# A change to a kernel

A Trainium2 kernel in raw Bass. Each change is traced through the code before it is run; then its result is given, and at the end why.

## The inputs

From the reference program:

~~~python
D_MODEL = 2048
BATCH = 1
SEQ = 256
DEPTH = 2
MIX = D_MODEL
D_MLA = MIX // 2
D_CONV = MIX - D_MLA
N_HEADS = 8
NOPE_DIM = 128
ROPE_DIM = 64
V_DIM = D_MLA // N_HEADS
QK_DIM = NOPE_DIM + ROPE_DIM
Q_LORA = 512
KV_LORA = 256
ROPE_THETA = 10000.0
Q_BLOCK = 128
CONV_K = 31
IN_COLS = Q_LORA + KV_LORA + ROPE_DIM + D_MLA + 2 * D_CONV + D_CONV
EPS = 1e-6
DEPTH_2 = 1
GRID_W = 64
D_MIX = D_MODEL
NH_A = 4
DH_A = D_MIX // 2 // NH_A
W_A = NH_A * DH_A
NH_B = 8
DH_B = (D_MIX - W_A) // NH_B
W_B = NH_B * DH_B
CHUNK = 64
WIN_ROWS_MAX = 8
WIN_COLS = 16
D_FF = ((8 * D_MODEL // 3 + 255) // 256) * 256
CONV_W = 3
N_MOD = 6
N_GATES = 4 * NH_A
IN_SIZES = (W_A, W_A, W_A, W_A, N_GATES, W_B, W_B, W_B)
IN_COLS_2 = sum(IN_SIZES)
IN_SPLITS = tuple(int(s) for s in np.cumsum(IN_SIZES)[:-1])
_drawn_inputs = setup_inputs
def setup_inputs(seed=0):
    out = dict(first_inputs(seed))
    for name, value in second_inputs(seed + 1).items():
        if name != "x":
            out[name + "_2"] = value
    return out
def setup_inputs(seed=0):
    import zlib
    import numpy as np
    out = dict(_drawn_inputs(seed))
    spreads = {}
    factors = {'ada_b': 2.794,
     'q_lat_g': 8.0,
     'kv_lat_g': 3.987,
     'q_norm_g': 8.0,
     'k_norm_g': 8.0,
     'glu_b': 8.0,
     'dw_b': 5.653,
     'conv_ln_g': 3.042,
     'conv_ln_b': 8.0,
     'b_pw': 5.612,
     'g_norm1_2': 8.0,
     'g_head_a_2': 45.2,
     'rpb_2': 8.0,
     'g_norm2_2': 8.0,
     'conv_b_2': 23.698,
     'g_final_2': 8.595}
    for name, (base, spread) in spreads.items():
        noise = np.random.default_rng([zlib.crc32(name.encode()), seed]).standard_normal(out[name].shape)
        drawn = base * np.exp(spread * noise) if base else spread * noise
        out[name] = __import__('jax').numpy.asarray(drawn.astype(out[name].dtype))
    for name, factor in factors.items():
        out[name] = (out[name] * factor).astype(out[name].dtype)
    return out
~~~

## The kernel

This version passes the check below. Parts that the changes do not touch are left out, as marked.

~~~python
from contextlib import ExitStack
import math
import concourse.bass as bass
from concourse import mybir
F32 = mybir.dt.float32
F32R = mybir.dt.float32r
I32 = mybir.dt.int32
ALU = mybir.AluOpType
ACT = mybir.ActivationFunctionType
AX_X = mybir.AxisListType.X
P = 128
T = 256
TT = T // P
DM = 2048
KT = DM // P
LAYERS = 2
# ... lines 17 to 20 left out
DC = 1024
CT = DC // P
TAPS = 31
NHA, DHA = 4, 256
# ... lines 25 to 34 left out
RAW, PARTS = 8, 4
# ... lines 36 to 72 left out
def program(nc, a, out):
    ctx = ExitStack()
    base = -(-nc.sbuf_base // 32) * 32
    with ctx:
# ... lines 77 to 97 left out
        ones, halves_of = ones_and_halves[:, 0:P], ones_and_halves[:, P:P + CB2]
# ... lines 99 to 121 left out
        g_qk = at("g_qk", W0 + 26, [P, LAYERS, 2, ROPE])
        rope_tab = at("rope_tab", W0 + 27, [P, 2, 4, TT, HALF])
        dwT = at("dwT", W0 + 29, [P, LAYERS, CT, TAPS])
# ... lines 125 to 137 left out
        UW = TAPS - 1 + T
# ... lines 139 to 147 left out
        dw_rows = at("dw_rows", W2, [TAPS, LAYERS, DC])
# ... lines 149 to 169 left out
        hA = at("hA", B1 + 16, [P, CT, T])
        kaT = at("kaT", B1 + 24, [P, CT, T])
        va_tok = at("va_tok", B1 + 32, [P, TT, DC])
# ... lines 173 to 177 left out
        g_T = at("g_T", 111, [4 * NHA, T])
        g_bias = at("g_bias", 80.25, [NHA, 4])
        i_row = at("i_row", 81, [NHA, 2, T])
        f_row = at("f_row", 83, [NHA, 2, T])
        l_row = at("l_row", 85, [NHA, 2, T])
        b_row = at("b_row", 87, [NHA, 2, T])
        one_row = at("one_row", 89, [NHA, T])
        m_row = at("m_row", 90, [NHA, 2, 2, T])
        sel = at("sel", 94, [NHA, NHA, P])
        a_col = at("a_col", 96, [P, 2, TT, NHA])
        decay = at("decay", 97, [P, 2, TT, T])
        floor_ = at("floor", 101, [P, 2, T])
        wts = at("wts", 103, [P, 2, TT, T])
        den = at("den", 107, [P, 2, T])
        htmp = at("htmp", 109, [P, 2, T])
# ... lines 193 to 197 left out
        banks_g = [[bank(f"gemm{p}{q}") for q in range(2)] for p in range(2)]
        stat = bank("stat")
        bankS, bankT, bankO = bank("bankS"), bank("bankT"), bank("bankO")
        ring3 = [bankS, bankT, bankO]
# ... lines 202 to 219 left out
        stat_ready = sem("stat_ready")
        stat_read = sem("stat_read")
# ... lines 222 to 255 left out
        mix_ready = sem("mix_ready")
        dve_step = sem("dve_step")
# ... lines 258 to 268 left out
        wts_ready = sem("wts_ready")
        num_ready = sem("num_ready")
        num_read = sem("num_read")
# ... lines 272 to 296 left out
        G = {}
        for l in range(LAYERS):
# ... lines 299 to 320 left out
        O_QB = O_G + 4 * NHA
# ... lines 322 to 328 left out
        G["mg"] = product("mg", w2, 1, 4 * NHA, full, 1, "s", h_hi, h_lo, plain(O_G))
        G["out2b"] = product("out2b", a["w_out_2"][0, DC:2 * DC], 8, CB, full[0:2], 8, "a", qbT, None, plain(0),
                             ada=(10, 16, 1))
        G["out2a"] = product("out2a", a["w_out_2"][0, 0:DC], 8, CB, full[0:2], 4, "a", hA_hi, hA_lo,
# ... lines 333 to 340 left out
        after = {id(g): n for g, n in zip(prods, prods[1:] + [None])}
# ... lines 342 to 350 left out
        for l in range(LAYERS):
            uses += ([f"norm{l}"] if l else []) + [f"lat_q{l}", f"lat_kv{l}", f"mod{2 + 3 * l}", f"mean{l}", f"var{l}",
                     f"mod{3 + 3 * l}"]
        uses += ["norm2", "mod8", "mod9", "cols"]
        uses += [u for h in range(NHA) for u in (f"den{h}_0", f"den{h}_1", f"hA{h}")]
        uses += ["norm3", "mod11", "norm4"]
        USE = {n: i for i, n in enumerate(uses)}
        def stat_write(pe, use):
            if USE[use]:
                pe.wait_ge(stat_read, USE[use])
        def stat_wait(e, use):
            e.wait_ge(stat_ready, USE[use] + 1)
        X_TR, PAR_TR, KR_TR, QK_TR, Y_TR = 0, 8, [11, 28], [12, 29], 45
        par_sources = []
        for l in range(LAYERS):
            par_sources.append([a[n][l] for n in ("ada_b", "norm_g", "q_lat_g", "kv_lat_g", "glu_b", "dw_b",
                                                  "conv_ln_g", "conv_ln_b", "b_pw")])
        par_sources.append([a["b_ada_2"][0], a["g_norm1_2"][0]])
        par_sources.append([a["g_head_a_2"][0], a["g_norm2_2"][0], a["g_final_2"], a["conv_b_2"][0], a["conv_w_2"][0, 0]])
        par_sources.append([a["conv_w_2"][0, 1], a["conv_w_2"][0, 2]]
                           + [a[n][l, 0:NOPE] for l in range(LAYERS) for n in ("q_norm_g", "k_norm_g")])
        n_const = sum(len(v) for v in par_sources) + 3 * LAYERS + 2
        def first_slot(slot):
# ... lines 374 to 379 stand in the diff
            return x[:, P - CB2:P - CB2 + KT].rearrange("p (j c) -> p c j", c=CB2)
        def rows_of(n):
            w, grp, _ = groups[n]
            return w[:, grp * GROUP:(grp + 1) * GROUP].rearrange("(k j) (c n) -> k c j n", j=AU, c=CB2)
        def none(i, k):
            pass
        def bodies(e, g, step):
            n = g.blocks // g.body
            if n > 1:
                with e.Fori(0, n) as i:
                    for k in range(g.body):
                        step(i, k)
            else:
                for k in range(g.body):
                    step(0, k)
        def ahead(e, g, prep, finish, beside=None):
            n = g.blocks // g.body
            follower = after[id(g)]
            def one(i, k, last):
                done = (lambda: finish(i, k)) if g.early else None
                if k + 1 < g.body:
                    prep(g, i, k + 1, (g, i, k), beside, done)
# ... lines 402 to 425 left out
        def half(g, k, q):
            if g.kind == "s":
                return banks_g[(g.b0 + k) % 2][0][0:g.cols, 0:T]
            cols = T if g.kind == "a" else g.cols
            return banks_g[(g.b0 + k) % 2][q][:, 0:cols]
# ... lines 431 to 438 left out
        def units_beside(before, u, units):
            if before is None:
                return range(0)
            g, _, k = before
# ... lines 443 to 455 left out
        def _(sp):
# ... lines 457 to 463 left out
            def load(g, i, k, before=None, _=None, __=None):
                if g is G["upa"] and before[0] is not g:
                    sp.wait_ge(hA_ready, NHA)
                for u, (k0, nk) in enumerate(g.units):
# ... lines 468 to 472 left out
                    dst = w_raw[:, fixed % RAW, 0:nk * g.cols].rearrange("p (k n) -> p k n", k=nk)
                    sp.dma_start(dst, src).then_inc(w_loaded[fixed % RAW], 16)
                    for m, j, row, f, _ in ada_pieces(before, u, len(g.units)):
                        if before[0] is G["upa"]:
                            wait_full(sp, G["out2a"], 1, G["out2a"].body - 1)
# ... lines 478 to 494 left out
        def _(pool):
            steps = [0]
            def link(ins):
                steps[0] += 1
                ins.then_inc(pool_step, 1)
                pool.wait_ge(pool_step, steps[0])
# ... lines 501 to 505 left out
            pool.memset(ones[:], 1.0).then_inc(ones_done, 1)
# ... lines 507 to 512 left out
            for l in range(LAYERS):
# ... lines 514 to 517 left out
                if l + 1 < LAYERS:
                    pool.wait_ge(gap_summed, l + 1)
                    pool.memset(acc_of(GAP_MOD[l + 1] + 1)[:], 0.0).then_inc(ada_zeroed, 1)
            wait_out(pool, G["outm", LAYERS - 1])
# ... lines 522 to 555 left out
            link(pool.affine_select(out=sel[:], in_=sel[:], compare_op=ALU.not_equal, fill=1.0, base=0,
                                    pattern=[[-1, NHA], [0, P]], channel_multiplier=1))
            pool.dma_start(g_bias[:], a["b_gates_2"][0].rearrange("(k r) -> r k", r=NHA),
# ... lines 559 to 563 left out
        def _(act):
            steps = [0]
            def link(ins):
                steps[0] += 1
                ins.then_inc(act_step, 1)
                act.wait_ge(act_step, steps[0])
            for n, v in enumerate((a["c"], a["c_2"])):
                act.dma_start(c_raw[:, n, :], v[0].rearrange("(k j) -> k j", j=AU).unsqueeze(1).to_broadcast(
# ... lines 572 to 581 left out
            for l in range(LAYERS):
# ... lines 583 to 588 left out
            def tr_copy(n, dst, gain=1.0):
                act.wait_ge(tr_ready, n + 1)
                sz = 1
                for d in dst.shape[1:]:
                    sz *= d
                src = ring3[n % 3][0:dst.shape[0], 0:sz]
                if len(dst.shape) == 3:
                    src = src.rearrange("p (a b) -> p a b", b=dst.shape[2])
                act.activation(dst, src, ACT.Copy, scale=gain).then_inc(tr_read, 1)
# ... lines 598 to 614 left out
            def halves(g, dst, func, bias_of=None, view=lambda x: x, beside=None):
                def finish(i, k):
                    wait_full(act, g, i, k)
                    for q in range(2):
                        kw = {} if bias_of is None else {"bias": bias_of(i, k, q)}
                        freed(act.activation(dst(i, k, q), view(half(g, k, q)), func, **kw), g, k)
                ahead(act, g, prep, finish, beside)
            def narrow(g, dst):
                def finish(i, k):
                    wait_full(act, g, i, k)
                    for q in range(2):
                        cols = slice(q * P, (q + 1) * P)
                        freed(act.activation(dst[:, cols], half(g, k, 0)[:, cols], ACT.Copy), g, k)
                ahead(act, g, prep, finish)
            def norm_root(r, buf):
# ... lines 630 to 634 left out
                act.activation(rstd[:, 0, :], stat[:, 0:T], ACT.Sqrt, scale=1.0 / DM,
                               bias=eps_t[:]).then_inc(stat_read, 1)
# ... lines 637 to 653 left out
            def attention(at_, lg, pt):
                def stage(_, s):
# ... lines 656 to 665 left out
                    if 0 <= h < NH:
                        n = NH * at_ + h
                        act.wait_ge(pt_ready, n + 1)
                        act.activation(pt[:, n % 2], bankT[:].rearrange("p (t q) -> p t q", t=TT),
# ... lines 670 to 683 left out
            for l in range(LAYERS):
# ... lines 685 to 687 left out
                def full_copy(_, v, l=l):
# ... lines 689 to 708 left out
                for s, (use, n) in enumerate(((f"lat_q{l}", QLORA), (f"lat_kv{l}", KVLORA))):
                    stat_wait(act, use)
                    ins = act.activation(rstd[:, s, :], stat[:, 0:T], ACT.Sqrt, scale=1.0 / n, bias=eps_t[:])
                    ins.then_inc(stat_read, 1)
# ... lines 713 to 727 left out
                act.wait_ge(stat_read, USE[f"mean{l}"] + 1)
# ... lines 729 to 732 left out
                def channel_norm(_, n, l=l, p0=p0):
                    if n == VAR_STEP + 1:
                        stat_wait(act, f"var{l}")
                        act.activation(rstd[:, 0, :], stat[:, 0:T], ACT.Sqrt, scale=1.0 / DC,
                                       bias=eps_t[:]).then_inc(stat_read, 1)
# ... lines 738 to 746 left out
                act.activation(k_tok[:, :, :, NOPE:QK], krope[:].unsqueeze(2).to_broadcast([P, TT, NH, ROPE]),
# ... lines 748 to 767 left out
                for b in range(16):
                    dst = (qnT, knT, qrT, krT)[b // 4]
                    c = PQ + 2 * l + b // 4
                    tr_copy(QK_TR[l] + b, dst[0:(P, ROPE)[b // 8], 2 * (b % 4):2 * (b % 4) + 2, :],
                            par[:, c:c + 1] if b < 8 else 1.0)
                attend = attention(l, logit, probT)
                def attend_and_split(_, s, l=l, attend=attend):
# ... lines 775 to 781 left out
                ahead(act, G["outcb", l], prep, none, lambda _, s: attend_and_split(_, s + HALF_STEPS))
# ... lines 783 to 792 left out
            halves(G["va"], lambda i, k, q: va_tok[:, q, bass.ds(i * (2 * CB) + k * CB, CB)], ACT.Copy)
            halves(G["oa"], lambda i, k, q: tile_of(oaT, i, k, q, 2), ACT.Sigmoid)
            narrow(G["mg"], g_T)
            def mlstm(_, s):
                if s == 0:
                    act.wait_ge(rows_ready, 1)
                    act.wait_ge(gate_bias_loaded, 16)
                    for d in range(2):
                        act.activation(i_row[:, d, :], bankT[0:NHA, d * T:(d + 1) * T], ACT.Identity,
                                       bias=g_bias[:, 2 * d:2 * d + 1])
                        ins = act.activation(f_row[:, d, :], bankS[0:NHA, d * T:(d + 1) * T], ACT.Identity,
# ... lines 804 to 808 left out
                elif s == MLSTM_FIRST:
                    stat_wait(act, "cols")
                    act.activation(a_col[:].rearrange("p d t h -> p (d t h)"), stat[:, 0:4 * NHA], ACT.Copy).then_inc(stat_read, 1)
                    act.wait_ge(stat_read, USE["cols"] + 1)
                h, d = divmod(s - MLSTM_FIRST, 3)
                if 0 <= h < NHA and d < 2:
# ... lines 815 to 818 left out
                    act.activation(floor_[:, d, :], bankT[:, T:2 * T], ACT.Exp, scale=-1.0).then_inc(decay_done, 1)
# ... lines 820 to 825 left out
            def head_square(h):
                act.wait_ge(hA_done, h + 1)
                act.activation(hA_sq[:], hA[:, 2 * h:2 * h + 2, :], ACT.Square).then_inc(hA_squared, 1)
            def head_root(h):
                stat_wait(act, f"hA{h}")
                act.activation(hstd[:, h % 2, :], stat[:, 0:T], ACT.Sqrt, scale=1.0 / DHA,
                               bias=eps_t[:]).then_inc(stat_read, 1)
            def head_high(h):
                act.wait_ge(hA_ready, h + 1)
                split_hi(hA[:, 2 * h:2 * h + 2, :], hA_hi[:, 2 * h:2 * h + 2, :])
            ahead(act, G["out2b"], prep, none, mlstm)
            head_high(NHA - 2)
            head_root(NHA - 1)
            head_high(NHA - 1)
            squares(G["out2a"], 3)
# ... lines 841 to 857 left out
        def _(dve):
            steps = [0]
            def link(ins):
                steps[0] += 1
                ins.then_inc(dve_step, 1)
                dve.wait_ge(dve_step, steps[0])
# ... lines 864 to 866 left out
            def ada_add(n, j, m, fixed, rounds):
# ... lines 868 to 870 left out
                dve.scalar_tensor_tensor(out=acc, in0=(ada_late if n == 11 else ada_raw)[:, slot, :],
                                         scalar=c_act[:, 0 if n < 6 else 1, bass.ds(m, 1)],
                                         in1=acc, op0=ALU.mult, op1=ALU.add).then_inc(ada_used, 1)
            def mod_out(n):
                stat_wait(dve, f"mod{n}")
                b = groups[n][2]
                ins = dve.tensor_tensor(by_half(mod[:, n, :]), summed_halves(stat), by_half(par[:, b:b + KT]), ALU.add)
                ins.then_inc(stat_read, 1)
                dve.wait_ge(stat_read, USE[f"mod{n}"] + 1)
            def ada_start(n):
                for j in range(AU):
# ... lines 882 to 886 left out
                    dve.scalar_tensor_tensor(out=acc, in0=first_slot(slot)[:, 0, :], scalar=c_act[:, 0, j:j + 1],
                                             in1=acc, op0=ALU.mult, op1=ALU.add).then_inc(ada_used, 1)
# ... lines 889 to 912 left out
            def norm_root(r):
                dve.wait_ge(stat_read, USE[f"norm{r}"] + 1)
                link(dve.reciprocal(rstd[:, 0, :], rstd[:, 0, :]))
            def norm(r, buf, gain, scale, shift):
                if r:
                    norm_root(r)
                if r in GAP_MOD:
                    dve.wait_ge(gap_summed, r)
                    b = groups[GAP_MOD[r]][2]
                    link(dve.tensor_tensor(by_half(mod[:, GAP_MOD[r], :]), summed_halves(bankO), by_half(par[:, b:b + KT]), ALU.add))
                if scale is not None:
                    link(dve.scalar_tensor_tensor(out=gainA[:], in0=mod[:, scale, :], scalar=1.0,
                                                  in1=par[:, gain:gain + KT], op0=ALU.add, op1=ALU.mult))
# ... lines 926 to 928 left out
                for t in range(KT + 2):
                    if t < KT:
                        dve.scalar_tensor_tensor(out=buf[:, t, :], in0=xT[:, t, :], scalar=per_tile[:, t:t + 1],
                                                 in1=rstd[:, 0, :], op0=ALU.mult, op1=ALU.mult).then_inc(t_ready, 1)
# ... lines 933 to 938 left out
            def attention(at_, lg, scale_of, mask_of, finish):
                def stage(_, s):
                    h = s
                    if h < NH:
# ... lines 943 to 945 left out
                        scores = bankS[:].rearrange("p (t k) -> p t k", t=TT)
                        for ts, scale in scale_of(h):
                            ins = dve.scalar_tensor_tensor(out=lg[:, b, ts, :], in0=scores[:, ts, :], scalar=scale,
                                                           in1=mask_of(h)[:, ts, :], op0=ALU.mult, op1=ALU.add)
                        link(ins)
                        link(dve.reduce_max(negmax[:, b, :], lg[:, b], AX_X))
                        dve.tensor_scalar(negmax[:, b, :], negmax[:, b, :], -1.0, None, ALU.mult).then_inc(max_ready, 1)
                    h = s - 2
                    if 0 <= h < NH:
# ... lines 955 to 958 left out
                        for t in range(TT):
                            ins = dve.tensor_scalar(lg[:, b, t, :], lg[:, b, t, :], rsums[:, b, t:t + 1], None, ALU.mult)
                        ins.then_inc(p_ready, 1)
                    h = s - 5
                    if 0 <= h < NH:
                        dve.wait_ge(o_ready, NH * at_ + h + 1)
                        finish(h, bankO[:, 0:T]).then_inc(o_read, 1)
                return stage
            splits = [0]
            def split_lo(src, hi, lo):
                splits[0] += 1
                dve.wait_ge(mix_hi_done, splits[0])
                dve.tensor_tensor(lo, src, hi.bitcast(F32), ALU.subtract).then_inc(mix_ready, 1)
            def residual(g, n, first=0, r=None):
                if r is not None:
                    dve.memset(sq_of[r][:, 1:3], 0.0).then_inc(sq_summed, 1)
                def finish(i, k):
                    if r is not None:
                        total = sq_of[r][:, 2]
                        dve.wait_ge(sq_ready, i * (2 * g.body) + (KT * r + 2 * k))
                        dve.wait_ge(sq_summed, i * g.body + (9 * (r - 1) + k + 1))
                        dve.tensor_tensor(total, total, sq_of[r][:, (k + 1) % 2], ALU.add).then_inc(sq_summed, 1)
                    wait_full(dve, g, i, k)
                    for q in range(2):
                        x = tile_of(xT, i, k, q, g.body, first)
                        ins = dve.scalar_tensor_tensor(out=x, in0=half(g, k, q), scalar=col_of(mod[:, n, :], i, k, q, g.body, first),
                                                       in1=x, op0=ALU.mult, op1=ALU.add)
# ... lines 986 to 995 left out
            for t in range(TT):
                ins = dve.tensor_scalar(wrap[:, 0, t, :], inv_freq[:], pos_f[:, t:t + 1], None, ALU.mult)
            link(ins)
            turns, ang = wrap[:, 1], wrap[:, 0]
            link(dve.tensor_scalar(turns, ang, 0.5 / math.pi, ROUND, ALU.mult, ALU.add))
            link(dve.tensor_scalar(turns, turns, ROUND, None, ALU.subtract))
            for part in TWO_PI:
                link(dve.scalar_tensor_tensor(out=ang, in0=turns, scalar=-part, in1=ang, op0=ALU.mult, op1=ALU.add))
            link(dve.tensor_scalar(ang, ang, PI_IN, -PI_IN, ALU.min, ALU.max))
            link(dve.tensor_scalar(cosT[:], ang, 0.5 * math.pi, None, ALU.add))
            link(dve.tensor_scalar(turns, cosT[:], PI_IN, -2.0 * math.pi, ALU.is_gt, ALU.mult))
# ... lines 1007 to 1016 left out
            for l in range(LAYERS):
# ... lines 1018 to 1022 left out
                def value_of_u(i, k, g, l=l, p0=p0):
# ... lines 1024 to 1028 left out
                    for q in range(2):
                        dst = u_pad[:, bass.ds(i * 2 + q + first, 1), TAPS - 1:UW].rearrange("p a b -> p (a b)")
                        ins = dve.scalar_tensor_tensor(out=dst, in0=half(g, k, q),
                                                       scalar=par[:, bass.ds(i * 2 + p0 + 70 + q + first, 1)],
                                                       in1=sig[:, q, :], op0=ALU.add, op1=ALU.mult)
                        freed(ins, g, k)
                through(G["ua", l], lambda i, k: value_of_u(i, k, G["ua", l]))
                dve.wait_ge(stat_read, USE[f"lat_kv{l}"] + 1)
                link(dve.reciprocal(rstd[:], rstd[:]))
                for j in range(6):
                    ins = dve.scalar_tensor_tensor(out=lat[:, j, :], in0=lat[:, j, :], scalar=par[:, p0 + 64 + j:p0 + 65 + j],
                                                   in1=rstd[:, 0 if j < 4 else 1, :], op0=ALU.mult, op1=ALU.mult)
                ins.then_inc(lat_ready, 1)
                through(G["ub", l], lambda i, k: value_of_u(i, k, G["ub", l]))
                def convolve(steps, l=l, p0=p0):
                    for n in steps:
                        pair, k = divmod(n, TAPS)
                        for c in range(2):
# ... lines 1047 to 1049 left out
                            if k == 0:
                                ins = dve.tensor_scalar(acc, src, w, par[:, p0 + 86 + ch:p0 + 87 + ch], ALU.mult, ALU.add)
                            else:
                                dve.wait_ge(conv_tap, CT * TAPS * l + 2 * (n - 1) + c + 1)
                                ins = dve.scalar_tensor_tensor(out=acc, in0=src, scalar=w, in1=acc,
                                                               op0=ALU.mult, op1=ALU.add)
# ... lines 1056 to 1059 left out
                through(G["gate", l], none, lambda _, v: convolve(range(2 * v, 2 * v + 2)))
                mod_out(3 * l + 2)
                through(G["cgate", l], none, lambda _, v: convolve(range(split + 6 * v, min(split + 6 * v + 6, conv_steps))))
# ... lines 1063 to 1065 left out
                mean = stat[:, 0:T].unsqueeze(1).to_broadcast([P, CT, T])
                dve.scalar_tensor_tensor(out=conv[:], in0=mean, scalar=-1.0 / DC, in1=conv[:], op0=ALU.mult,
                                         op1=ALU.add).then_inc(stat_read, 1)
                def rope_tables(l=l):
                    dve.wait_ge(rope_done, 1)
                    for n in range(2):
                        for j, (angle, c) in enumerate(((cosT, 0), (sinT, 1), (cosT, 1), (sinT, 0))):
                            gain = g_qk[:, l, n, c * HALF:(c + 1) * HALF].unsqueeze(1).to_broadcast([P, TT, HALF])
                            ins = dve.tensor_tensor(rope_tab[:, n, j], angle[:], gain, ALU.mult)
                    link(ins)
                def rotate(x1, x2, tabs, tmp):
                    for j, u in enumerate((x1, x2, x2, x1)):
                        ins = dve.tensor_tensor(tmp[j], u, tabs[j], ALU.mult)
# ... lines 1079 to 1081 left out
                def k_rotate(l=l):
# ... lines 1083 to 1085 left out
                    dve.tensor_tensor(ss[:, 0, :].rearrange("p (t h) -> p t h", t=TT),
                                      ss[:, 0, :].rearrange("p (t h) -> p t h", t=TT),
                                      ss_rope[:].unsqueeze(2).to_broadcast([P, TT, NH]), ALU.add).then_inc(qk_ss, 1)
                def k_scale(l=l):
# ... lines 1090 to 1092 left out
                    for t in range(TT):
                        for h in range(NH):
                            ins = dve.tensor_scalar(k_tok[:, t, h, :], k_tok[:, t, h, :],
                                                    ss[:, 0, t * NH + h:t * NH + h + 1], None, ALU.mult)
                    ins.then_inc(qk_ready, 1)
                def q_rotate(l=l):
                    wait_out(dve, G["q", l])
                    dve.wait_ge(q_squared, G["q", l].body * (l + 1))
                    rotate(q_tok[:, :, :, NOPE:NOPE + HALF], q_tok[:, :, :, NOPE + HALF:QK],
                           [rope_tab[:, 0, j].unsqueeze(2).to_broadcast([P, TT, NH, HALF]) for j in range(4)],
                           [ropet[:, j] for j in range(4)]).then_inc(qk_ready, 1)
                def q_root(l=l):
                    dve.wait_ge(qk_std, 2 * l + 2)
                    link(dve.reciprocal(ss[:, 1, :], ss[:, 1, :]))
                    link(dve.tensor_scalar(ss[:, 1, :], ss[:, 1, :], QK ** -0.5, None, ALU.mult))
                def channel_norm(_, n, l=l):
                    if n == VAR_STEP + 2:
                        dve.wait_ge(stat_read, USE[f"var{l}"] + 1)
                        link(dve.reciprocal(rstd[:, 0, :], rstd[:, 0, :]))
                        for c in (0, 4):
                            dve.tensor_tensor(conv[:, c:c + 4, :], conv[:, c:c + 4, :],
                                              rstd[:, 0:1, :].to_broadcast([P, 4, T]), ALU.mult).then_inc(ln_scaled, 1)
# ... lines 1115 to 1119 left out
                def pw_out(i, k, g=g, p0=p0):
                    wait_full(dve, g, i, k)
                    for q in range(2):
                        c = 2 * k + q
                        freed(dve.scalar_tensor_tensor(out=cgate[:, c, :], in0=half(g, k, q),
                                                       scalar=par[:, p0 + 110 + c:p0 + 111 + c], in1=cgate[:, c, :],
                                                       op0=ALU.add, op1=ALU.mult), g, k)
# ... lines 1127 to 1132 left out
                attend = attention(l, logit, lambda h: [(slice(t, t + 1), ss[:, 1, t * NH + h:t * NH + h + 1]) for t in range(TT)],
                                   lambda h: causal[:],
                                   lambda h, o: dve.tensor_tensor(gate[:, h, :], o, gate[:, h, :], ALU.mult))
                def attend_and_split(_, s, attend=attend):
# ... lines 1137 to 1141 left out
                through(G["outcb", l], residual(G["outcb", l], 3 * l + 2, DM // 2 // P),
                        lambda _, s: attend_and_split(_, s + HALF_STEPS))
# ... lines 1144 to 1154 left out
            def attend_and_sum(_, s, attend=attend):
                attend(_, s)
# ... lines 1157 to 1165 left out
            pairT = lambda x: x.rearrange("p (s t) -> p s t", s=TT)
            def gate_rows():
                dve.wait_ge(soft_ready, 1)
                dve.wait_ge(sel_done, 1)
                link(dve.scalar_tensor_tensor(out=f_row[:], in0=f_row[:], scalar=0.0, in1=l_row[:],
                                              op0=ALU.min, op1=ALU.subtract))
                for d in range(2):
                    ins = dve.tensor_tensor_scan(way[d](b_row[:, d, :]), one_row[:], way[d](f_row[:, d, :]), 0.0,
                                                 ALU.mult, ALU.add)
                link(ins)
                link(dve.tensor_tensor(i_row[:], i_row[:], b_row[:], ALU.subtract))
                for d in range(2):
                    ins = dve.tensor_tensor_scan(way[d](m_row[:, d, 0, :]), one_row[:], way[d](i_row[:, d, :]), -3e38,
                                                 ALU.mult, ALU.max)
                link(ins)
                link(dve.tensor_tensor(m_row[:, :, 1, :], m_row[:, :, 0, :], b_row[:], ALU.add))
                dve.tensor_scalar(m_row[:, :, 0, :], m_row[:, :, 0, :], -1.0, None, ALU.mult).then_inc(rows_done, 1)
            def head_decay(n):
                dve.wait_ge(row_bcast, n + 1)
                dve.tensor_tensor(decay[:, n % 2], bankT[:, 0:T].unsqueeze(1).to_broadcast([P, TT, T]),
                                  (lower, causal)[n % 2][:], ALU.add).then_inc(decay_in, 1)
            def head_weights(n):
                d = n % 2
                dve.wait_ge(decay_done, n + 1)
                dve.scalar_tensor_tensor(out=wts[:, d], in0=pairT(bankS[:]), scalar=DHA ** -0.5, in1=decay[:, d],
                                         op0=ALU.mult, op1=ALU.mult).then_inc(wts_ready, 1)
# ... lines 1192 to 1206 stand in the diff
                    dve.wait_ge(hA_done, h + 1)
            def mlstm(_, s):
                if s == 1:
                    gate_rows()
                h, step = divmod(s - MLSTM_FIRST, 3)
                if 0 <= h <= NHA:
                    if step == 0:
                        if h:
                            head_output(2 * h - 2)
                            head_output(2 * h - 1)
                        if h < NHA:
                            head_decay(2 * h)
                        if h >= 3:
                            head_low(h - 3)
                        if h >= 2:
                            head_norm(h - 2)
                    elif h < NHA and step == 1:
                        head_decay(2 * h + 1)
                        head_weights(2 * h)
                    elif h < NHA:
                        head_weights(2 * h + 1)
            def head_norm(h):
                dve.wait_ge(stat_read, USE[f"hA{h}"] + 1)
                link(dve.reciprocal(hstd[:, h % 2, :], hstd[:, h % 2, :]))
                for c in (2 * h, 2 * h + 1):
                    ins = dve.scalar_tensor_tensor(out=hA[:, c, :], in0=hA[:, c, :], scalar=par[:, PB + c:PB + c + 1],
                                                   in1=hstd[:, h % 2, :], op0=ALU.mult, op1=ALU.mult)
                link(ins)
                dve.tensor_tensor(hA[:, 2 * h:2 * h + 2, :], hA[:, 2 * h:2 * h + 2, :], oaT[:, 2 * h:2 * h + 2, :],
                                  ALU.mult).then_inc(hA_ready, 1)
            def head_low(h):
                split_lo(hA[:, 2 * h:2 * h + 2, :], hA_hi[:, 2 * h:2 * h + 2, :], hA_lo[:, 2 * h:2 * h + 2, :])
# ... lines 1239 to 1241 left out
            head_low(NHA - 2)
            head_norm(NHA - 1)
            head_low(NHA - 1)
            through(G["out2a"], residual(G["out2a"], 8, r=3))
            norm(3, scr2, PB + 8, 10, 9)
            def glu_dve(i, k, g, i0):
                wait_full(dve, g, i, k)
                for q in range(2):
                    if k == 0:
                        src, acc = half(g, k, q), glu[:, q, :]
                        w = [par[:, bass.ds(i * 2 + 2 * i0 + first + q, 1)] for first in (PB + 84, PC, PC + FT)]
                        dve.tensor_scalar(acc, src, w[1], None, ALU.mult).then_inc(glu_tap, 1)
                        dve.wait_ge(glu_tap, i * 4 + (4 * i0 + 2 * q + 1))
                        dve.scalar_tensor_tensor(out=acc[:, 1:T], in0=src[:, 0:T - 1], scalar=w[0], in1=acc[:, 1:T],
                                                 op0=ALU.mult, op1=ALU.add).then_inc(glu_tap, 1)
                        dve.wait_ge(glu_tap, i * 4 + (4 * i0 + 2 * q + 2))
                        ins = dve.scalar_tensor_tensor(out=acc[:, 0:T - 1], in0=src[:, 1:T], scalar=w[2],
                                                       in1=acc[:, 0:T - 1], op0=ALU.mult, op1=ALU.add)
                        freed(ins, g, k)
                    else:
                        dve.wait_ge(glu_out, i * 2 + (2 * i0 + q + 1))
                        ins = dve.tensor_tensor(glu[:, q, :], glu[:, q, :], half(g, k, q), ALU.mult)
# ... lines 1264 to 1276 left out
        def _(pe):
            def multiply(g, beside=None, ready=None, by_tile=False):
                def step(i, k):
                    b = g.b0 + k
                    if b >= 2:
                        pe.wait_ge(g_free[b % 2], i * g.body + 2 * (b // 2))
                    for u, (k0, nk) in enumerate(g.units):
                        n, fixed = g.unit(i, k, u)
                        tiles = by_tile and k == 0
                        if ready is not None and k == 0 and not by_tile:
                            pe.wait_ge(ready[0], ready[1](k0 + nk))
                        if g.native:
                            wait_loaded(pe, g, i, k, u)
                            slots = [w_raw[:, fixed % RAW]]
                        else:
                            pe.wait_ge(w_split, n + 1 - g.unsplit)
                            slots = [w_hi[:, fixed % PARTS], w_lo[:, fixed % PARTS]]
                        ws = [w[:, 0:nk * g.cols].rearrange("p (k n) -> p k n", k=nk) for w in slots]
                        qs, ts = range(1 if g.kind == "s" else 2), range(nk)
                        order = [(q, t) for t in ts for q in qs] if tiles else [(q, t) for q in qs for t in ts]
                        for q, t in order:
                            if tiles and q == 0:
                                pe.wait_ge(ready[0], ready[1](k0 + t + 1))
                            kt = k0 + t
                            if g.kind == "s":
                                pick = lambda w, x: (w[:, t, :], x[:, kt, :])
                            elif g.kind == "a":
                                pick = lambda w, x: (w[:, t, q * P:(q + 1) * P], x[:, kt, :])
                            else:
                                pick = lambda w, x: (x[:, kt, q * P:(q + 1) * P], w[:, t, :])
                            parts = [(ws[0], g.hi)] if g.native else [(ws[0], g.hi), (ws[0], g.lo), (ws[1], g.hi)]
                            for j, (w, x) in enumerate(parts):
                                left, right = pick(w, x)
                                last = pe.matmul(half(g, k, q), left, right, start=(kt == 0 and j == 0),
                                                 stop=(u == len(g.units) - 1 and t == nk - 1 and j == len(parts) - 1))
                        last.then_inc(w_used, 1)
                        if beside is not None:
                            beside(i, k * len(g.units) + u)
                bodies(pe, g, step)
            def summed(use, tiles, cols=T):
                stat_write(pe, use)
                for n, x in enumerate(tiles):
                    last = pe.matmul(stat[:, 0:cols], ones[:], x, start=(n == 0), stop=(n == len(tiles) - 1))
                last.then_inc(stat_ready, 1)
            def reduce_mod(n):
                pe.wait_ge(ada_used, AU * (n + 1))
                stat_write(pe, f"mod{n}")
                acc = acc_of(n)
                n_acc = acc.shape[1] // AC
                for t in reversed(range(AC_T)):
                    for j in range(n_acc):
                        last = pe.matmul(stat[:, CB2 * t:CB2 * t + P], acc[:, j * AC + t * P:j * AC + (t + 1) * P],
                                         ones_and_halves[:, CB2:], start=(j == 0), stop=(j == n_acc - 1))
                last.then_inc(stat_ready, 1)
            def norm_first(buf):
                stat_write(pe, "norm0")
                for t in range(KT):
                    pe.wait_ge(sq_ready, t + 1)
                    last = pe.matmul(stat[:, 0:T], ones[:], buf[:, t, :], start=(t == 0), stop=(t == KT - 1))
                last.then_inc(stat_ready, 1)
            def norm(r):
                acc = acc_of(GAP_MOD[r]) if r in GAP_MOD else None
                def mod_tiles(ts):
                    for t in ts:
                        last = pe.matmul(bankO[:, CB2 * t:CB2 * t + P], acc[:, t * P:(t + 1) * P], ones_and_halves[:, CB2:],
                                         start=True, stop=True)
                    return last
                stat_write(pe, f"norm{r}")
                pe.wait_ge(sq_summed, 9 * r)
                for q in range(2):
                    pe.matmul(stat[:, 0:T], ones[:], sq_of[r][:, 2, q, :], start=(q == 0), stop=False)
# ... lines 1348 to 1350 left out
                for q in range(2):
                    pe.wait_ge(sq_ready, KT * (r + 1) - 1 + q)
                    last = pe.matmul(stat[:, 0:T], ones[:], sq_of[r][:, 1, q, :], start=False, stop=(q == 1))
                last.then_inc(stat_ready, 1)
# ... lines 1355 to 1360 left out
            def attention(at_, scores, v_of, lg, pt, skip=False):
                def stage(_, s):
# ... lines 1363 to 1367 left out
                    if 0 <= h < NH:
# ... lines 1369 to 1372 left out
                        for kt in range(TT):
                            q0 = kt * P if skip else 0
                            last = pe.matmul(bankO[:, q0:T], v_of(h, kt), pt[:, n % 2, kt, q0:T],
# ... lines 1376 to 1378 left out
                    if 0 <= h < NH:
# ... lines 1380 to 1383 left out
                        for kt in range(TT):
                            for t in range(kt if skip else 0, TT):
                                last = pe.transpose(bankT[:, kt * T + t * P:kt * T + (t + 1) * P],
# ... lines 1387 to 1392 left out
            for b in range(8):
                dst = tr_bank(X_TR + b)
                for j in range(2):
                    for t in range(TT):
                        kt = 2 * b + j
                        last = pe.transpose(dst[:, j * T + t * P:j * T + (t + 1) * P], x_tok[:, t, kt * P:(kt + 1) * P], ident[:])
# ... lines 1399 to 1401 left out
            for b, ss_ in enumerate(((0, 1, 2), (3, 4))):
                dst = tr_bank(PAR_TR + b)
                c = 0
                for s in ss_:
                    n = sum(v.shape[0] for v in par_sources[s]) // P
                    last = pe.transpose(dst[:, c:c + n], par_rows[0:n, s, :], ident[0:n, 0:n])
                    c += n
                last.then_inc(tr_ready, 1)
            dst = tr_bank(PAR_TR + 2)
            for l in range(LAYERS):
                for c in range(CT):
                    j = (l * CT + c) * TAPS
                    last = pe.matmul(dst[:, j:j + TAPS], dw_rows[:, l, c * P:(c + 1) * P], ident[0:TAPS, 0:TAPS],
# ... lines 1415 to 1419 left out
            for l in range(LAYERS):
                if l:
                    norm(l)
                multiply(G["lat", l], ready=(h_ready, lambda t: KT * l + t), by_tile=True)
                multiply(G["krope", l])
                multiply(G["ua", l])
                wait_out(pe, G["krope", l])
                dst = tr_bank(KR_TR[l])
                for t in range(TT):
                    last = pe.transpose(dst[:, t * ROPE:(t + 1) * ROPE], kropeT[:, t * P:(t + 1) * P], ident[0:ROPE, 0:ROPE])
                last.then_inc(tr_ready, 1)
                pe.wait_ge(lat_squared, l + 1)
                summed(f"lat_q{l}", [lat_sq[:, j, :] for j in range(4)])
                summed(f"lat_kv{l}", [lat_sq[:, j, :] for j in (4, 5)])
                multiply(G["ub", l])
                reduce_mod(3 * l + 2)
                multiply(G["gate", l])
                pe.wait_ge(h_full_ready, l + 1)
                def mean(pair, l=l):
                    if pair == 0:
                        stat_write(pe, f"mean{l}")
                    pe.wait_ge(conv_tap, CT * TAPS * l + 2 * TAPS * (pair + 1))
                    for c in (2 * pair, 2 * pair + 1):
                        last = pe.matmul(stat[:, 0:T], ones[:], conv[:, c, :], start=(c == 0), stop=(c == CT - 1))
                    if pair == CT // 2 - 1:
                        last.then_inc(stat_ready, 1)
                multiply(G["cgate", l], lambda _, n: mean(MEAN_STEPS.index(n)) if n in MEAN_STEPS else None)
                pe.wait_ge(lat_ready, l + 1)
                multiply(G["kv", l])
                def variance(_, n):
                    if n == LAST_MEAN_STEP:
                        mean(CT // 2 - 1)
                    if n == VAR_STEP:
                        pe.wait_ge(ln_squared, l + 1)
                        summed(f"var{l}", [ln_sq[:, c, :] for c in range(CT)])
                multiply(G["q", l], variance)
                multiply(G["pw", l], ready=(un_ready, lambda t: CT * l + t))
                wait_out(pe, G["q", l])
                for b in range(16):
                    if b in (4, 8):
                        pe.wait_ge(qk_ready, 2 * l + b // 4)
                    dst = tr_bank(QK_TR[l] + b)
                    c0, c1 = ((0, NOPE), (NOPE, QK))[b // 8]
                    for j in range(2):
                        for t in range(TT):
                            last = pe.transpose(dst[0:c1 - c0, j * T + t * P:j * T + (t + 1) * P],
# ... lines 1466 to 1468 left out
                def scores(h):
                    for t in range(TT):
                        keys = (t + 1) * P
                        o = bankS[:, t * T:t * T + keys]
# ... lines 1473 to 1479 left out
                multiply(G["outca", l], attend)
                reduce_mod(3 * l + 3)
                multiply(G["outcb", l], lambda _, s: attend(_, s + HALF_STEPS))
                multiply(G["outm", l], ready=(mix_ready, lambda t: 2 * l + t // 4))
            norm(2)
            multiply(G["qb"], ready=(h_ready, lambda t: KT * 2 + t), by_tile=True)
            multiply(G["kb"])
            multiply(G["vb"])
            wait_out(pe, G["vb"])
            def scores2(h):
                for t in range(TT):
                    last = pe.matmul(bankS[:, t * T:(t + 1) * T], qbT[:, h, t * P:(t + 1) * P], kbT[:, h, :],
                                     start=True, stop=True)
                return last
            attend = attention(2, scores2, lambda h, kt: vb_tok[:, kt, h * P:(h + 1) * P], logit2, probT2)
            def attend_and_sum(_, s, attend=attend):
                attend(_, s)
                if s == MOD_STEP:
                    reduce_mod(8)
            multiply(G["qa"], attend_and_sum)
            multiply(G["ka"])
            multiply(G["va"])
# ... lines 1502 to 1507 stand in the diff
            def mlstm(_, s):
                if s == 0:
                    for kind, dst in enumerate((bankT, bankS)):
                        for d in range(2):
                            c = 2 * NHA * d + NHA * kind
                            last = pe.matmul(dst[0:NHA, d * T:(d + 1) * T], ident[0:4 * NHA, c:c + NHA], g_T[:],
                                             start=True, stop=True)
                    last.then_inc(rows_ready, 1)
                elif s == MLSTM_FIRST:
                    pe.wait_ge(rows_done, 1)
                    pe.wait_ge(sel_done, 1)
                    stat_write(pe, "cols")
                    for d in range(2):
                        for t in range(TT):
                            j = (d * TT + t) * NHA
                            last = pe.matmul(stat[:, j:j + NHA], i_row[:, d, t * P:(t + 1) * P], ident[0:NHA, 0:NHA],
                                             start=True, stop=True)
                    last.then_inc(stat_ready, 1)
                h, step = divmod(s - MLSTM_FIRST, 3)
                if not 0 <= h < NHA:
# ... lines 1528 to 1533 stand in the diff
                            last = pe.matmul(bankS[:, t * T:(t + 1) * T], kaT[:, 2 * h + j, t * P:(t + 1) * P],
                                             qaT[:, 2 * h + j, :], start=(j == 0), stop=(j == 1))
                if step < 2:
                    n = 2 * h + step
                    if n:
                        pe.wait_ge(decay_done, n)
                    pe.matmul(bankT[:], sel[:, h, :], m_row[:, step].rearrange("p a t -> p (a t)"),
                              start=True, stop=True).then_inc(row_bcast, 1)
                    if step == 1 and h:
# ... lines 1543 to 1564 stand in the diff
            multiply(G["upb"])
            pe.wait_ge(G_ready, FT)
            multiply(G["down"])
            norm(4)
            for b in range(8):
                dst = tr_bank(Y_TR + b)
                for j in range(4):
                    kt = 4 * (b % 4) + j
                    if b < 4:
                        pe.wait_ge(t_ready, KT * 4 + kt + 1)
                    last = pe.transpose(dst[:, j * P:(j + 1) * P], fin[:, kt, (b // 4) * P:(b // 4 + 1) * P], ident[:])
                last.then_inc(tr_ready, 1)
_INS = ["x", "c", "positions", "ada_w", "ada_b", "norm_g", "w_in", "q_lat_g", "w_q_up", "kv_lat_g", "w_kv_up",
        "q_norm_g", "k_norm_g", "glu_b", "dw_w", "dw_b", "conv_ln_g", "conv_ln_b", "w_pw", "b_pw", "w_out",
        "c_2", "w_ada_2", "b_ada_2", "g_norm1_2", "w_in_2", "b_gates_2", "g_head_a_2", "rpb_2", "w_out_2",
        "g_norm2_2", "w_up_2", "conv_w_2", "conv_b_2", "w_down_2", "g_final_2"]
def kernel(**inputs):
    import numpy as np
    import concourse.bacc as bacc
    from concourse.bass_utils import run_bass_kernel_spmd as run
    nc = bacc.Bacc("TRN2", target_bir_lowering=False, num_devices=1)
    arrays = {f"in_{n}": np.ascontiguousarray(inputs[n]) for n in _INS}
    arrays["in_inv_freq"] = (1.0 / (np.float32(ROPE_THETA) ** (np.arange(0, ROPE, 2, dtype=np.float32) / np.float32(ROPE)))).astype(np.float32)
# ... lines 1588 to 1593 left out
~~~

## The check

Each version is built for the chip and then run in the instruction-level simulator with its race detector on. The run must end, and the outputs must be finite and agree with the reference within bounds. A version can fail by a data race, a semaphore race, a deadlock, NaN or inf, wrong values, a read of memory that it has not written, or a refusal by the build. The simulator fills memory that was never written with NaN and refuses most reads of bytes that still belong to an earlier tile.

## Change 1, to the kernel above

~~~diff
--- before.py
+++ after.py
@@ -374,6 +374,12 @@
             return ada_raw[:, slot:slot + 1, :] if slot < ASLOTS else ada_first[:, slot - ASLOTS:slot - ASLOTS + 1, :]
         def acc_of(n):
             return {0: ada_acc0, 1: ada_acc1}.get(n, (ada_even, ada_odd)[n % 2])
+        def apart(h, d):
+            return h == NHA - 1 and d == 1
+        def den_of(h, d):
+            return (bankT if apart(h, d) else stat)[:, 0:T]
+        def num_of(h, d):
+            return bankS if apart(h, d) else bankO
         def by_half(x):
             return x.rearrange("p (c j) -> p c j", c=CB2)
         def summed_halves(x):
@@ -1192,15 +1198,16 @@
             def head_output(n):
                 h, d = divmod(n, 2)
                 stat_wait(dve, f"den{h}_{d}")
-                link(dve.scalar_tensor_tensor(out=den[:, d, :], in0=stat[:, 0:T], scalar=-1.0, in1=floor_[:, d, :],
+                total = den_of(h, d)
+                link(dve.scalar_tensor_tensor(out=den[:, d, :], in0=total, scalar=-1.0, in1=floor_[:, d, :],
                                               op0=ALU.mult, op1=ALU.max))
-                dve.tensor_tensor(den[:, d, :], den[:, d, :], stat[:, 0:T], ALU.max).then_inc(stat_read, 1)
+                dve.tensor_tensor(den[:, d, :], den[:, d, :], total, ALU.max).then_inc(stat_read, 1)
                 dve.wait_ge(stat_read, USE[f"den{h}_{d}"] + 1)
                 link(dve.reciprocal(den[:, d, :], den[:, d, :]))
                 dve.wait_ge(num_ready, n + 1)
                 inv = den[:, d:d + 1, :].to_broadcast([P, 2, T])
                 dst = hA[:, 2 * h:2 * h + 2, :] if d == 0 else htmp[:]
-                dve.tensor_tensor(dst, pairT(bankO[:]), inv, ALU.mult).then_inc(num_read, 1)
+                dve.tensor_tensor(dst, pairT(num_of(h, d)[:]), inv, ALU.mult).then_inc(num_read, 1)
                 dve.wait_ge(num_read, n + 1)
                 if d:
                     dve.tensor_tensor(hA[:, 2 * h:2 * h + 2, :], hA[:, 2 * h:2 * h + 2, :], htmp[:], ALU.add).then_inc(hA_done, 1)
@@ -1502,6 +1509,16 @@
             multiply(G["oa"])
             multiply(G["mg"])
             reduce_mod(9)
+            def head_num(h, d):
+                n = 2 * h + d
+                if n and not apart(h, d):
+                    pe.wait_ge(num_read, n)
+                for j in range(2):
+                    for t in range(TT):
+                        c = h * DHA + j * P
+                        last = pe.matmul(num_of(h, d)[:, j * T:(j + 1) * T], va_tok[:, t, c:c + P], wts[:, d, t, :],
+                                         start=(t == 0), stop=(t == TT - 1))
+                last.then_inc(num_ready, 1)
             def head_sum(h):
                 pe.wait_ge(hA_squared, h + 1)
                 summed(f"hA{h}", [hA_sq[:, j, :] for j in range(2)])
@@ -1528,6 +1545,7 @@
                     return
                 if step == 0:
                     if h:
+                        head_num(h - 1, 1)
                         pe.wait_ge(wts_ready, 2 * h)
                     for t in range(TT):
                         for j in range(2):
@@ -1543,22 +1561,19 @@
                         head_sum(h - 1)
                 else:
                     for d in range(2):
-                        n = 2 * h + d
-                        pe.wait_ge(wts_ready, n + 1)
-                        summed(f"den{h}_{d}", [wts[:, d, t, :] for t in range(TT)])
-                        if n:
-                            pe.wait_ge(num_read, n)
-                        for j in range(2):
-                            for t in range(TT):
-                                c = h * DHA + j * P
-                                last = pe.matmul(bankO[:, j * T:(j + 1) * T], va_tok[:, t, c:c + P], wts[:, d, t, :],
-                                                 start=(t == 0), stop=(t == TT - 1))
-                        last.then_inc(num_ready, 1)
+                        pe.wait_ge(wts_ready, 2 * h + d + 1)
+                        if not apart(h, d):
+                            stat_write(pe, f"den{h}_{d}")
+                        for t in range(TT):
+                            last = pe.matmul(den_of(h, d), ones[:], wts[:, d, t, :], start=(t == 0), stop=(t == TT - 1))
+                        last.then_inc(stat_ready, 1)
+                        if d == 0 or apart(h, d):
+                            head_num(h, d)
             wait_out(pe, G["mg"])
             pe.wait_ge(o_read, NH * 3)
             multiply(G["out2b"], mlstm)
             head_sum(NHA - 1)
-            multiply(G["out2a"], ready=(mix_ready, lambda t: 2 * LAYERS + t // 2))
+            multiply(G["out2a"], ready=(mix_ready, lambda t: 2 * LAYERS + (t + 1) // 2), by_tile=True)
             norm(3)
             multiply(G["upa"], ready=(h_ready, lambda t: KT * 3 + t), by_tile=True)
             reduce_mod(11)
~~~

### Trace

1. Hunks in order.
 - Hunk 1 adds `apart`, `den_of` and `num_of`: only (3,1) moves, its denominator to `bankT[:, 0:T]` and its numerator to `bankS`; all other pairs keep `stat` and `bankO`.
 - Hunk 2 makes `head_output` on VectorE read through these names.
 - Hunk 3 adds `head_num` on TensorE (`num_read`, `num_ready`, `va_tok`, `wts`).
 - Hunk 4 calls `head_num(h - 1, 1)` at step 0 of head h.
 - Hunk 5 rewrites step 2: denominators, then only numerators (h,0) and (3,1). It drops `summed`, and drops `stat_write` for (3,1).
 - Hunk 6 gives `out2a` `by_tile=True` and the count `(t + 1) // 2`.

2. Counts of `num_ready`. Step 2 of head 0 issues (0,0), raising it to 1. Step 0 of head 1 issues (0,1), giving 2. Head 1 gives 3, then 4 in step 0 of head 2; head 2 gives 5, then 6 in step 0 of head 3. Step 2 of head 3 issues (3,0) and (3,1), giving 7 and 8. `head_output(n)` waits for n + 1, so order and total match. No pair is lost to `if not 0 <= h < NHA: return`, because (3,1) is issued inside head 3.

3. Is `bankO` overwritten before it is read? `head_num(h, d)` waits `pe.wait_ge(num_read, n)` for n = 1 to 6. Before (2,1), n = 5, `num_read` 5 means that `head_output(4)` finished reading. For n = 0 `pe.wait_ge(o_read, NH * 3)` stands before the loop. The pair (3,1) skips the wait, but it writes `bankS`.

4. Is `bankS` free for (3,1)? It holds head 3's scores, read by `head_weights(6)` and `head_weights(7)`, which raise `wts_ready` to 7 and 8. Step 2 with d = 1 waits `2 * 3 + 1 + 1 = 8` first. Both reads are therefore complete, and the bank conflict with VectorE does not arise.

5. Is `bankT` free for the (3,1) denominator? Its last write is the broadcast for n = 7 in step 1. VectorE reads columns 0 to 255 in `head_decay(7)`; ScalarE reads columns 256 to 511 for `floor_` and increments `decay_done`. `head_weights(7)` waits `decay_done` 8 and comes after `head_decay(7)` on VectorE. Its `wts_ready` increment therefore follows the ScalarE read, and VectorE's own read is ordered into it through `decay_in`, whose ScalarE wait is left out. Independently, VectorE's queue is FIFO and `head_weights(7)` is a later instruction there, reading the `decay` made from that read. The `start=True` clearing of the whole bank's bits harms no open group.

6. The `stat` sequence. `uses` lists den h_0, den h_1, hA h. TensorE increments `stat_ready` as den0_0, den0_1, hA0 (step 1 of head 1), den1_0, and so on to den3_0, den3_1, hA3. Could den3_1 without `stat_write` spoil the counting? The increment lands early, perhaps before den3_0 is read, but the Trainium skill's TensorE page says that matmuls complete in program order, so the wait `USE["den3_0"] + 1` still implies den3_0. Its data in `stat` stays intact since den3_1 lies in `bankT`. `stat_read` still advances once per use, both by VectorE in order. `head_sum(3)` then waits for `USE["hA3"]`, which includes both reads.

7. The moved numerator keeps `wts[:, 1]` alive longer. Could `head_weights(2h + 1)` overwrite it first? On VectorE, step 0 of head h runs `head_output(2h - 1)`, with `dve.wait_ge(num_ready, n + 1)` equal to `num_ready` 2h, raised by `head_num(h - 1, 1)`. The overwrite is two steps later on the same queue, after that wait. For head 1: wait 2, then `head_weights(3)` in step 2. For `wts[:, 0]`, `num_ready` 2h - 1 has been met as well. The read inside `head_num(h - 1, 1)` is covered by `wts_ready` 2h, waited in the previous step 2.

8. Deadlock around the move. Step 0 of head 1: TensorE waits `num_read` 1, which `head_output(0)` gives; that needs den0_0 and `num_ready` 1, both issued in step 2 of head 0. `head_output(1)` needs den0_1, whose `stat_write` needs only den0_0 read, then `num_ready` 2, which TensorE now issues. TensorE then does scores and the broadcast.
 VectorE now waits on the same numbered TensorE step rather than the earlier one. Does the surrounding product allow it? `through` is left out, but in that same VectorE hook `head_decay(2 * h)` waits `row_bcast` 2h + 1, also issued in TensorE's step 0 of head h. That dependence already passes, and `head_num` only precedes it.

9. End of the chain. VectorE's step 0 with h = 4 runs `head_output(6)` and `(7)`. TensorE already issued everything for them in step 2 of head 3. There (3,0) waits `num_read` 6, from `head_output(5)` in VectorE's step 0 of head 3. After that (3,1) waits only for `wts_ready` 8. No cycle.

10. Operands. `bankT[:, 0:T]` and `bankS[:]` are PSUM tensors viewed as `stat` and `bankO` were. VectorE may take only one tensor from PSUM: `total` pairs with `floor_` or `den`, and the numerator with `inv`, all SBUF. Each group is 256 columns within one bank; a numerator's two j groups run one after the other on disjoint columns.

11. `out2a` with `by_tile`. For tile kt the wait is `4 + (kt + 2) // 2`: kt 0 and 1 give 5, 2 and 3 give 6, 6 and 7 give 8. `split_lo` increments `mix_ready` once per head after the high half exists, above the 4 from the layers. Head h fills tiles 2h and 2h + 1, so each wait matches.
 The interleaved order opens q = 0 and q = 1 together. Is that one zero region? `out2a` has kind "a", and `half` returns `banks_g[...][q]`, two banks, so neither `start` clears the other. Each q still starts at kt 0 and stops at the last tile; `last` is the final matmul issued, so `w_used` stays sound. For head 3's tiles, `head_low(3)` depends on `head_sum(3)`, issued before this product.

12. Later use of the borrowed banks. The printed `Y_TR` transposes come after `out2a`, whose `mix_ready` 8 depends on `hA_done` 4 and so on reads of `bankT` and `bankS`.

13. Weighing. No fault is found. The riskiest accesses are the ungated writes of (3,1) into `bankT` and `bankS`, closed by `pe.wait_ge(wts_ready, 2 * h + d + 1)` at 8. The omitted `through` and ScalarE lines leave slight doubt. The forecast is a pass.

Verdict before the run: it passes the check (chance of passing: 90 in 100).

### Result

The version passed the check. It also gave the right result on a Trainium2 chip.

## Why change 1 passed

A near version failed with a data race:

~~~text
PsumBankConflict: PSUM bank conflict (core 0): DVE READ(stat) and the earlier PE WRITE(stat) both use PSUM bank 4, partitions 0-31, and nothing orders them: the earlier instruction is PE instruction #7875 and engine DVE is only synchronized with PE instructions through #7869.
Prior Instruction I-16276 :  PE Matmult out=[dt.float32@stat_set+256:[[512, 128], [1, 256]]] in=[dt.float32@wts_148_set+768:[[1024, 128], [1, 256]], dt.float32@ones_and_halves_63_set:[[130, 128], [1, 128]]] start_tensor_calc=False stop_tensor_calc=True tile_size=(128, 128) tile_position=(0, 0)  update:S[stat_ready]++1
[cut]
~~~

From that version to this one (the hunks that bear on the fault; 3 others are left out):

~~~diff
--- before.py
+++ after.py
@@ -375,6 +375,10 @@
         def acc_of(n):
             return {0: ada_acc0, 1: ada_acc1}.get(n, (ada_even, ada_odd)[n % 2])
-        def num_of(d, j):
-            return banks_g[0][j][:, T:2 * T] if d else bankO[:, j * T:(j + 1) * T]
+        def apart(h, d):
+            return h == NHA - 1 and d == 1
+        def den_of(h, d):
+            return (bankT if apart(h, d) else stat)[:, 0:T]
+        def num_of(h, d):
+            return bankS if apart(h, d) else bankO
         def by_half(x):
             return x.rearrange("p (c j) -> p c j", c=CB2)
@@ -1195,5 +1199,5 @@
                 h, d = divmod(n, 2)
                 stat_wait(dve, f"den{h}_{d}")
-                total = stat[:, d * T:(d + 1) * T]
+                total = den_of(h, d)
                 link(dve.scalar_tensor_tensor(out=den[:, d, :], in0=total, scalar=-1.0, in1=floor_[:, d, :],
                                               op0=ALU.mult, op1=ALU.max))
@@ -1550,20 +1561,13 @@
                         head_sum(h - 1)
                 else:
-                    stat_write(pe, f"den{h}_0")
                     for d in range(2):
-                        n = 2 * h + d
-                        pe.wait_ge(wts_ready, n + 1)
+                        pe.wait_ge(wts_ready, 2 * h + d + 1)
+                        if not apart(h, d):
+                            stat_write(pe, f"den{h}_{d}")
                         for t in range(TT):
-                            last = pe.matmul(stat[:, d * T:(d + 1) * T], ones[:], wts[:, d, t, :],
-                                             start=(t == 0), stop=(t == TT - 1))
+                            last = pe.matmul(den_of(h, d), ones[:], wts[:, d, t, :], start=(t == 0), stop=(t == TT - 1))
                         last.then_inc(stat_ready, 1)
-                        if h:
-                            pe.wait_ge(num_read, n - 1)
-                        for j in range(2):
-                            for t in range(TT):
-                                c = h * DHA + j * P
-                                last = pe.matmul(num_of(d, j), va_tok[:, t, c:c + P], wts[:, d, t, :],
-                                                 start=(t == 0), stop=(t == TT - 1))
-                        last.then_inc(num_ready, 1)
+                        if d == 0 or apart(h, d):
+                            head_num(h, d)
             wait_out(pe, G["mg"])
             pe.wait_ge(o_read, NH * 3)
~~~

The easiest break was TensorE starting the second denominator of a head while VectorE still reads the first. The near version did that. It ran `stat_write(pe, f"den{h}_0")` once per head and put both denominators in halves of `stat`. The message names the write: `stat_set+256`, with `wts` offset +768 (d = 1, t = 1), #7875, stop. VectorE is synchronised only through #7869. Six back lie one earlier den_1 matmul, four numerator matmuls and then the last den_0 matmul, so the reader is likely the den_0 read. The head is not named.

The columns are disjoint, but the Trainium skill's PSUM page sets the deciding rule: two engines must not touch one bank and quadrant at once, even at different columns. The message applies the same rule.

In this version every denominator in `stat` passes `stat_write(pe, f"den{h}_{d}")`, which waits for the previous user's `stat_read`. Only (3,1) skips it, and `den_of` puts it in `bankT`, a different bank. `pe.wait_ge(wts_ready, 2 * h + d + 1)` equals 8 there. `head_weights(7)` raises that count after its `decay_done` wait, and it follows `head_decay(7)` and `head_weights(6)` on VectorE. So the readers of `bankT` and `bankS` are done before (3,1) writes either bank.

The trace in hindsight. The forecast was right. Steps 4, 5 and 6 decided it: `wts_ready` 8 releases `bankS` and `bankT`, and the early `stat_ready` increment of (3,1) spoils neither the counting nor den3_0, which stays in `stat`. No step about the kernel's behaviour is found false; step 1 only miscounts the hunks, since the diff prints five and the `out2a` line stands in the fifth, not in a sixth. The counts of steps 2, 3, 9 and 11 recount to the same values. Step 5 notes that ScalarE's `decay_in` wait is left out, but then closes the point by VectorE's order. Step 8 rests partly on the left-out `through`; the pass settles that doubt about a deadlock for the simulator, and the right result on the chip settles it for that run.

To carry over. When a wait before a PSUM write is dropped to let TensorE run ahead, check that the write goes to a bank no other engine still reads, not merely to other columns, and find the wait that proves that bank's last readers are done.
